# A change to a kernel

A Trainium2 kernel in raw Bass. Each change is traced through the code before it is run; then its result is given, and at the end why.

## The inputs

From the reference program:

~~~python
D_MODEL = 2048
BATCH = 1
SEQ = 256
DEPTH = 1
CONV_WIDTH = D_MODEL // 2
CONV_KERNEL = 31
SSM_WIDTH = D_MODEL // 2
SSM_GROUP = 16
SSM_GROUPS = SSM_WIDTH // SSM_GROUP
SSM_STATE = 64
N_BRANCHES = 2
IN_WIDTH = 2 * CONV_WIDTH + SSM_WIDTH + N_BRANCHES * D_MODEL
PEER_HEADS = 8
PEER_KEYS = 128
PEER_EXPERTS = PEER_KEYS * PEER_KEYS
PEER_QDIM = 256
PEER_HALF = PEER_QDIM // 2
PEER_TOPK = 16
PEER_TOKEN_BLOCK = 128
RMS_EPS = 1e-6
LN_EPS = 1e-5
DT_MIN = 1e-3
DT_MAX = 1e-1
DEPTH_2 = 2
CHUNK = 64
N_MIXERS = 2
EPS = 1e-6
A_HEADS = 16
A_HEAD_DIM = 128
A_INNER = A_HEADS * A_HEAD_DIM
CONV_K = 4
B_HEADS = 16
B_HEAD_DIM = 128
B_INNER = B_HEADS * B_HEAD_DIM
LEFT_CHUNKS = 8
BAND = (LEFT_CHUNKS + 1) * CHUNK
REL_CLIP = 256
_drawn_inputs = setup_inputs
def setup_inputs(seed=0):
    out = dict(first_inputs(seed))
    for name, value in second_inputs(seed + 1).items():
        if name != "x":
            out[name + "_2"] = value
    return out
def setup_inputs(seed=0):
    import zlib
    import numpy as np
    out = dict(_drawn_inputs(seed))
    spreads = {}
    factors = {'b_gate': 6.134,
     'conv_ln_b': 4.147,
     'ssm_a_re': 8.0,
     'ssm_b_re': 2.775,
     'ssm_b_im': 2.827,
     'ssm_c_re': 2.778,
     'ssm_c_im': 2.892,
     'norm_w_2': 3.129,
     'a_out_norm_w_2': 5.368,
     'b_q_norm_w_2': 8.0,
     'b_k_norm_w_2': 8.0}
    for name, (base, spread) in spreads.items():
        noise = np.random.default_rng([zlib.crc32(name.encode()), seed]).standard_normal(out[name].shape)
        drawn = base * np.exp(spread * noise) if base else spread * noise
        out[name] = __import__('jax').numpy.asarray(drawn.astype(out[name].dtype))
    for name, factor in factors.items():
        out[name] = (out[name] * factor).astype(out[name].dtype)
    return out
~~~

## The kernel

This version passes the check below. Parts that the changes do not touch are left out, as marked.

~~~python
from contextlib import ExitStack
import concourse.bass as bass
import concourse.mybir as mybir
import numpy as np
from concourse.alu_op_type import AluOpType as ALU
F32 = mybir.dt.float32
F32R = mybir.dt.float32r
U32 = mybir.dt.uint32
ACT = mybir.ActivationFunctionType
AX_X = mybir.AxisListType.X
P = 128
KB = 256
# ... lines 13 to 18 left out
def param_columns():
    at, cols = 0, {}
# ... lines 21 to 24 left out
        cols[name] = (at, n)
# ... lines 26 to 35 left out
    def add(name, start, n, k=2048):
# ... lines 37 to 75 left out
PLAN, FIRST = weight_plan()
NBLOCK = len(PLAN)
# ... lines 78 to 80 left out
def running(counts):
    out, total = [], 0
    for n in counts:
        total += n
        out.append(total)
# ... lines 86 to 97 stand in the diff
    global EMPTIED
    PAIR[stage] = len(EMPTIED)
# ... lines 100 to 110 left out
FREED = [EMPTIED[:i + 1].count(e) for i, e in enumerate(EMPTIED)]
LN_AFTER = 3
# ... lines 113 to 119 stand in the diff
            elif j == 4 and c - LN_AFTER in (1, 2):
                steps.append(("ln", 0, 2 * (c - LN_AFTER) - 1))
    steps += [("ssm", 8, j) for j in (4, 6, 8)]
    taps = [("conv", c, j) for c in range(PE_CHANNELS, 8, 2) for j in range(6)]
    due = {}
    for i, (n, s) in enumerate((n, s) for n in range(FIRST["glu"], FIRST["val"]) for s in (7, 15)):
        ready = taps and n >= FIRST["glu"] + 4 * (taps[0][1] // 2 + 1)
# ... lines 127 to 152 left out
def plan_cores(events, n_steps):
# ... lines 154 to 158 left out
        core = flight[state["turn"] % len(flight)]
# ... lines 160 to 181 left out
    half_steps, split = halves(), set()
    def call():
        mine = [x for x in next(half_steps, []) if x]
        split.update(x[1] for x in mine if x[0] == "half")
# ... lines 186 to 207 left out
def plan_delta():
    due, forced = {}, {}
    flight, ready, gated, done, split = [], [], [], set(), []
# ... lines 211 to 223 left out
        core = flight[turn % len(flight)]
# ... lines 225 to 277 left out
        self.engine, self.sem, self.n = engine, semaphore, 0
    def wrote(self, instruction):
        instruction.then_inc(self.sem, 1)
        self.n += 1
    def settle(self, but=0):
        self.engine.wait_ge(self.sem, self.n - but)
def build(nc, x, consts, params, weights, bcT, keysT, u_tab, v_tab, a_small, rel_rev, out):
    D, T, NCH = 2048, 256, 16
    TAPS, TAPS_A = 31, 4
# ... lines 287 to 293 left out
    NSLOT, NSLOT_A, NHI, BLOCK = 5, 4, 3, 2048
# ... lines 295 to 297 left out
    def sem(name):
        return ctx.enter_context(nc.semaphore(name))
    ps = ctx.enter_context(nc.psum_tensor("ps", [P, 8, 512], F32))
# ... lines 301 to 310 left out
    def at(kb, *shape, dtype=F32):
        n = int(np.prod(shape))
        if dtype == F32:
            base, size = (0, LOW) if kb < LOW else (LOW, 206 - LOW)
        else:
            base, size = kb, n / KB
        first = int((kb - base) * KB)
        assert first + n <= size * KB, (kb, shape)
        v = place(base, size, dtype)[:, first:first + n]
        if len(shape) == 1:
            return v
        names = "abcd"[:len(shape)]
        sizes = {k: s for k, s in zip(names[1:], shape[1:])}
        return v.rearrange(f"p ({' '.join(names)}) -> p {' '.join(names)}", **sizes)
    def rat(kb, *shape):
        return at(kb, *shape, dtype=F32R)
# ... lines 327 to 332 left out
    def Pm(name, k=0, n=1):
        a = PCOL[name][0] + k
        return par[:, a:a + n]
    ident, ones, upto = C("ident"), C("ones"), C("upto")
    def slot(n):
        return n % NSLOT_A if n < N_A else (n - N_A) % NSLOT
    def loads(n):
        if n < N_A:
            return n // NSLOT_A + 1
        return (n - N_A) // NSLOT + 1 + (N_A // NSLOT_A if slot(n) < NSLOT_A else 0)
    def w_raw(n):
        return at(8 * slot(n), BLOCK)
    def w_lo(n):
        return rat(8 * slot(n), BLOCK)
    def w_hi(n):
# ... lines 348 to 354 stand in the diff
    squares_at = [at(128, NCH, T), at(177, NCH, T), at(145, NCH, T)]
    uT = at(96, 8, T)
    glu = at(104, 8, T + TAPS - 1)
    conv_hi, conv_lo, conv = rat(185, 8, T), rat(113, 8, T), at(113, 8, T)
# ... lines 359 to 362 left out
    co = at(181, 10, NJ)
# ... lines 364 to 374 stand in the diff
    side, sg = at(169, 2, 2, T), at(173, 2, 2, T)
# ... lines 376 to 394 left out
    route = [at(191 + t / 2, NSEL) for t in range(2)]
# ... lines 396 to 401 stand in the diff
    raw = [at(146, 2, T + 3), at(148.25, 2, T + 3)]
# ... lines 403 to 417 left out
    w_loaded = [sem(f"w_loaded{i}") for i in range(NSLOT)]
# ... lines 419 to 424 left out
    act_wrote, dve_wrote, pool_wrote = sem("act_wrote"), sem("dve_wrote"), sem("pool_wrote")
    w_hi_done, w_lo_dve, w_lo_pool = sem("w_hi_done"), sem("w_lo_dve"), sem("w_lo_pool")
    gemm_done, acc_free_act, acc_free_dve = sem("gemm_done"), sem("acc_free_act"), sem("acc_free_dve")
    xT_transposed = sem("xT_transposed")
    squared, ssq_done, root_done = sem("squared"), sem("ssq_done"), sem("root_done")
    h_scaled, h_hi_done = sem("h_scaled"), sem("h_hi_done")
    h_lo_dve, h_lo_pool = sem("h_lo_dve"), sem("h_lo_pool")
    coef_act, coef_dve = sem("coef_act"), sem("coef_dve")
    conv_tapped, conv_hi_done, conv_lo_done = sem("conv_tapped"), sem("conv_hi_done"), sem("conv_lo_done")
# ... lines 434 to 440 stand in the diff
    expert_done, gate_neg, gate_exp, route_done = sem("expert_done"), sem("gate_neg"), sem("gate_exp"), sem("route_done")
# ... lines 442 to 445 left out
    tile_r2, tile_scaled, tile_hi = sem("tile_r2"), sem("tile_scaled"), sem("tile_hi")
    tile_lo_dve, tile_lo_pool = sem("tile_lo_dve"), sem("tile_lo_pool")
# ... lines 448 to 466 left out
    te, ve, se, ge, sy = nc.tensor, nc.vector, nc.scalar, nc.gpsimd, nc.sync
# ... lines 468 to 548 left out
    def tensor_program():
        def mm(out_, lhsT, rhs, start=True, stop=True):
            return te.matmul(out_, lhsT, rhs, start=start, stop=stop, skip_group_check=True)
        def passes(out_, w, x_, start, stop):
            mm(out_, w[0], x_[0], start, False)
            mm(out_, w[0], x_[1], False, False)
            return mm(out_, w[1], x_[0], False, stop)
# ... lines 556 to 563 left out
        def block(n):
            if LO_DVE[n]:
                te.wait_ge(w_lo_dve, LO_DVE[n])
            if LO_POOL[n]:
                te.wait_ge(w_lo_pool, LO_POOL[n])
            width = PLAN[n][3]
            return tuple(v.rearrange("p (k n) -> p k n", n=width) for v in (w_hi(n), w_lo(n)))
# ... lines 571 to 581 stand in the diff
                        acc = acc_bank(pair)
# ... lines 583 to 590 stand in the diff
                            last.then_inc(gemm_done, 1)
                        if tick is not None:
                            tick(m, c * kn + k)
                    f += 1
                    if f % 2 == 0:
                        if after_pair is not None:
                            after_pair(f // 2 - 1)
                        pair += 1
            return pair
        def sum_squares(r, i):
            te.wait_ge(squared, 8 * r + i + 1)
            for half in range(2):
                c = 2 * i + half
                last = mm(ps[:, 3, 0:T], ones, squares_at[r][:, c, :], c == 0, c == NCH - 1)
            if i == 7:
                last.then_inc(ssq_done, 1)
# ... lines 607 to 618 stand in the diff
                te.wait_ge(x_loaded[i // 4], 16)
            acc_free(i)
            acc = acc_bank(i)
            for half in range(2):
                c = 2 * i + half
                for t in range(2):
                    last = te.transpose(acc[:, half, t * P:(t + 1) * P], x_tok[:, t, c * P:(c + 1) * P], ident)
            last.then_inc(xT_transposed, 1)
            if i:
# ... lines 628 to 638 stand in the diff
                te.wait_ge(y_added, LN_AFTER + 1)
# ... lines 640 to 649 left out
        def inputs(c):
# ... lines 651 to 655 left out
                te.wait_ge(acc_free_act, FREED[PAIR["u"] + 3])
                for plane in range(2):
                    for i in range(4):
                        rows = slice(32 * i, 32 * i + 32)
                        last = mm(bank4[:, plane, i, :], bT[rows, plane, :], uT[rows, c, :])
                last.then_inc(bu_done, 1)
        def outputs(c):
                if c in (LN_AFTER, LN_AFTER + 1):
                    te.wait_ge(ln_act, 1 if c == LN_AFTER else 3)
                if c:
                    te.wait_ge(y_added, c)
# ... lines 667 to 678 stand in the diff
                convolution_mean(j)
            elif kind == "ssm":
                ssm(c, j)
        def branch_tick(n, s):
# ... lines 683 to 687 left out
        def convolution(i):
            acc_free(PAIR["taps", i])
            te.wait_ge(acc_free_dve, FREED[PAIR["glu", i]])
            acc = acc_bank(PAIR["taps", i])
            for half in range(2):
                c = 2 * i + half
                for k in range(TAPS):
# ... lines 695 to 697 left out
                    last = mm(acc[:, half, :], dw_diag[:, b % 2, k % 8, :], glu[:, c, k:k + T], k == 0, k == TAPS - 1)
# ... lines 699 to 708 stand in the diff
        def z_ready(k):
# ... lines 710 to 722 left out
        linear(FIRST["w_out"], PAIR["w_out"], 16, 16, (merged_hi, merged_lo), merged_ready, add_x,
               after_pair=squares_behind(1))
# ... lines 725 to 747 left out
        def finish_tile(t, j):
            if j < 4:
                pair = PAIR["tile"] + 4 * t + j
                te.wait_ge(peer_copied, 4 * t + j + 1)
                acc_free(pair)
                for i in range(4):
                    c = 4 * j + i
                    last = te.transpose(ps[:, pair % 3, i * P:(i + 1) * P], peer_tok[:, t, c * P:(c + 1) * P], ident)
                last.then_inc(tile_turned, 1)
            elif j == 4:
                sums = ps[:, 3, 0:2 * P].rearrange("p (a n) -> p a n", a=2)
                te.wait_ge(scores_copied, 16)
                if t:
                    te.wait_ge(tile_r2, t)
                for c in range(NCH):
                    te.wait_ge(tile_sq, 4 * t + c // 4 + 1)
                    last = mm(sums, ones, tile_squares[t][:, :, c, :], c == 0, c == NCH - 1)
                last.then_inc(tile_ssq, 1)
        def peer_step(kind, t, h, j):
# ... lines 767 to 770 left out
            else:
                finish_tile(t, j)
# ... lines 773 to 779 stand in the diff
                peer_step(*step)
# ... lines 781 to 795 left out
        for j in range(13):
# ... lines 797 to 806 stand in the diff
            for k in range(NCH):
                last = passes(ps[0:32, 4, 0:T], (small_hi[:, k, :], small_lo[:, k, :]),
# ... lines 809 to 824 left out
        def delta_step(p, j):
# ... lines 826 to 901 left out
            elif j == 28:
                te.wait_ge(c_vc[p % 2], 4 * (p // 2) + 3)
                te.wait_ge(o_sq, p + 1)
                mm(ps[:, b1, :], ones, d.sqb[:, 0:2, :]).then_inc(o_sum, 1)
# ... lines 906 to 909 left out
        def delta_tick(n, s):
            if (n, s) == (FIRST["a_in"] + 2, 7):
                decay_turn()
            forced_steps(DELTA_DUE.get((n, s), ()), delta_step)
# ... lines 914 to 920 stand in the diff
            elif (p, part) == (0, 1):
# ... lines 922 to 960 left out
        def attention_step(p, j):
# ... lines 962 to 983 left out
            elif j == 7:
# ... lines 985 to 987 left out
                te.wait_ge(acc_free_act, b_ready(p, "v"))
# ... lines 989 to 995 left out
        def attention_tick(n, s):
# ... lines 997 to 999 left out
        n = FIRST["b_in"]
# ... lines 1001 to 1007 stand in the diff
                for half in range(2):
                    w = block(n + half)
# ... lines 1010 to 1047 left out
    def scalar_program():
        link = Link(se, act_wrote)
        def split(n, j):
            if j == 0:
                se.wait_ge(w_loaded[slot(n)], 16 * loads(n))
                if n >= NHI:
# ... lines 1054 to 1061 stand in the diff
                for c in range(BLOCK // kn // P):
                    for k in range(kn):
                        split_tick(m, c * kn + k)
                        if tick is not None:
                            tick(m, c * kn + k)
                    f += 1
                    if f % 2 == 0:
                        if evacuate is not None:
                            se.wait_ge(gemm_done, DONE_AT[m])
                            evacuate(f // 2 - 1, acc_bank(pair), pair)
                        pair += 1
            return pair
        def square(r, i):
            cs = slice(2 * i, 2 * i + 2)
            se.activation(squares_at[r][:, cs], xT[:, cs], ACT.Square).then_inc(squared, 1)
        def rms(r):
# ... lines 1078 to 1087 stand in the diff
                se.wait_ge(cw_done, c - 1)
# ... lines 1089 to 1097 left out
            square(0, i)
# ... lines 1099 to 1107 stand in the diff
        linear(FIRST["u"], PAIR["u"], 8, 16, evac_u)
        se.activation(dt_, Pm("log_dt", 0, NJ), ACT.Exp).then_inc(coef_act, 1)
# ... lines 1110 to 1113 left out
        se.activation(c_, th, ACT.Sin, scale=0.5).then_inc(coef_act, 1)
        def layer_norm(j):
            if j == 0:
                se.wait_ge(ln_summed, 1)
                se.activation(mean, ps[:, 3, 0:T], ACT.Copy, scale=1.0 / 1024).then_inc(ln_act, 1)
# ... lines 1119 to 1141 left out
        def branch_tick(n, s):
# ... lines 1143 to 1157 left out
        def taps_done_by_products(i):
# ... lines 1159 to 1167 left out
            last.then_inc(acc_free_act, 1)
        def evac_gates(first):
            def evac(i, acc, pair):
                f = first + 2 * i
                se.activation(gates[:, f, :], acc[:, 0, :], ACT.Sigmoid, bias=Pm("b_gate", f))
# ... lines 1173 to 1179 stand in the diff
            linear(n, PAIR["glu", q], 2, 16, None, branch_tick)
            linear(n + 2, PAIR["glu", q] + 1, 2, 16, evac_glu(q), branch_tick)
# ... lines 1182 to 1189 left out
        for h in range(2):
            cs = slice(4 * h, 4 * h + 4)
            se.activation(z_hi[:, cs], z_f32[:, cs], ACT.Copy).then_inc(z_hi_done, 1)
# ... lines 1193 to 1203 left out
        n, pair = FIRST["val"], PAIR["val"]
# ... lines 1205 to 1232 left out
        def finish_tile(t, j):
            cols = slice(t * P, (t + 1) * P)
            squares = tile_squares[t]
            sums = ps[:, 3, 0:2 * P].rearrange("p (a n) -> p a n", a=2)
            if j < 4:
                se.wait_ge(acc_free_dve, FREED[PAIR["tile"] + 4 * t + j])
                cs = slice(4 * j, 4 * j + 4)
                se.activation(squares[:, 0, cs, :], xT[:, cs, cols], ACT.Square)
                for c in range(4 * j, 4 * j + 4):
                    last = se.activation(squares[:, 1, c, :], xT[:, c, cols], ACT.Square, scale=Pm("norm_final", c))
                last.then_inc(tile_sq, 1)
            elif j == 4:
                se.wait_ge(tile_ssq, t + 1)
                se.activation(squares[:, 0, 0, :], sums[:, 0, :], ACT.Sqrt, scale=1.0 / D,
                              bias=Pm("eps_rms")).then_inc(tile_root, 1)
# ... lines 1248 to 1258 stand in the diff
            elif kind == "tokens":
# ... lines 1260 to 1262 left out
        def route_tick(n, s):
# ... lines 1264 to 1285 left out
        for n in range(NGROUP):
# ... lines 1287 to 1295 left out
            if g == NGROUP // 2 - 1:
                if t == 0:
                    se.wait_ge(scores_done, 16)
                for b in range(4):
# ... lines 1300 to 1303 left out
                    se.activation(peer_tok[:, t, 512 * b:512 * (b + 1)], ps[:, 4 + b, :],
                                  ACT.Copy).then_inc(peer_copied, 1)
# ... lines 1306 to 1316 stand in the diff
                se.wait_ge(ab_added, 1)
# ... lines 1318 to 1322 left out
                se.activation(neg_a, Pm("a_log", 0, NH), ACT.Exp).then_inc(decay_act, 1)
# ... lines 1324 to 1389 left out
        def half_step(done, last_block, p):
            cs = slice(2 * p, 2 * p + 2)
# ... lines 1392 to 1402 left out
        def delta_tick(n, s):
# ... lines 1404 to 1409 left out
        n, pair = FIRST["a_in"], PAIR["a_in"]
# ... lines 1411 to 1460 left out
        def attention_tick(n, s):
# ... lines 1462 to 1488 left out
        for m, (g, kq) in enumerate(OUT_ORDER):
            n = FIRST["b_out"] + m
            attention_steps(ATTN_FORCED["out", n])
            for t in range(2):
# ... lines 1493 to 1496 left out
                if kq == 3:
# ... lines 1498 to 1501 left out
                    se.activation(y[i % 4], ps[:, ((0, 1), (2, 7))[g % 2][t], :], ACT.Copy).then_inc(y_copied, 1)
    def vector_program():
# ... lines 1504 to 1514 stand in the diff
            for m in range(n, n + n_blocks):
                for c in range(BLOCK // kn // P):
                    for k in range(kn):
                        split_tick(m, c * kn + k)
                        if tick is not None:
                            tick(m, c * kn + k)
                    f += 1
                    if f % 2 == 0:
                        if evacuate is not None:
                            ve.wait_ge(gemm_done, DONE_AT[m])
                            evacuate(f // 2 - 1, acc_bank(pair), pair)
                        pair += 1
            return pair
        def stt(out_, a, s, b, op0, op1):
            return ve.scalar_tensor_tensor(out=out_, in0=a, scalar=s, in1=b, op0=op0, op1=op1)
        def rms(r, gains):
            root = squares_at[r][:, 0, :]
            ve.wait_ge(root_done, r + 1)
            link.wrote(ve.reciprocal(root, root))
# ... lines 1534 to 1552 stand in the diff
        a_re, a_im = Pm("a_re", 0, NJ), Pm("a_im", 0, NJ)
# ... lines 1554 to 1560 left out
        for i, part in enumerate(TWO_PI):
            ve.wait_ge(coef_dve, 4 + i)
            stt(th, n_, -part, th, ALU.mult, ALU.add).then_inc(coef_dve, 1)
# ... lines 1564 to 1609 left out
        def layer_norm(j):
# ... lines 1611 to 1615 left out
            elif j >= 2:
# ... lines 1617 to 1625 left out
                for c0 in (0, 4):
                    ve.wait_ge(conv_hi_done, c0 // 4 + 1)
                    ve.tensor_tensor(conv_lo[:, c0:c0 + 4], conv[:, c0:c0 + 4], conv_hi[:, c0:c0 + 4],
                                     ALU.subtract).then_inc(conv_lo_done, 1)
        def ssm(c, j):
            if j == 6 and c:
                ve.wait_ge(y_done, c)
                stt(uT[:, c - 1, :], uT[:, c - 1, :], Pm("ssm_d", c - 1), ps[:, 3, 0:T], ALU.mult,
                    ALU.add).then_inc(y_added, 1)
            if c < 8:
# ... lines 1636 to 1642 stand in the diff
                for plane in range(2):
# ... lines 1644 to 1648 left out
            if j == 6:
                kr, ki = (wide(k[:, 4 * c:4 * c + 4].unsqueeze(2), [P, 4, 32]) for k in (k_re, k_im))
                ve.wait_ge(bc_loaded[c % 2], 16 * (c // 2 + 1))
                if c:
                    ve.wait_ge(y_done, c)
# ... lines 1654 to 1658 left out
                link.wrote(ve.tensor_tensor(cnew[1], cT[:, 0], ki, ALU.mult))
# ... lines 1660 to 1670 stand in the diff
                ve.wait_ge(phase_done, c + 1)
# ... lines 1672 to 1698 left out
            elif j == 5:
# ... lines 1700 to 1703 left out
                link.settle()
# ... lines 1705 to 1714 stand in the diff
            elif kind == "ln":
# ... lines 1716 to 1718 left out
        def branch_tick(n, s):
            if (n, s) in BRANCH_DUE:
                branch(*BRANCH_DUE[n, s])
        def evac_glu(q):
            def evac(i, acc, pair):
                ve.wait_ge(acc_free_act, FREED[pair])
# ... lines 1725 to 1739 left out
        for h in range(2):
            cs = slice(4 * h, 4 * h + 4)
# ... lines 1742 to 1750 left out
        def evac_wgate(q):
            def evac(i, acc, pair):
# ... lines 1753 to 1760 left out
                ve.tensor_tensor(merged_lo[:, f:f + 2], merged[:, f:f + 2], merged_hi[:, f:f + 2],
                                 ALU.subtract).then_inc(merged_lo_done, 1)
            return evac
        n, pair = FIRST["val"], PAIR["val"]
        for q in range(4):
            pair = linear(n, pair, 2, 8, evac_val(q))
            pair = linear(n + 2, pair, 2, 8, evac_wgate(q))
# ... lines 1768 to 1773 stand in the diff
                link.wrote(ve.max(out=o, in_=values))
# ... lines 1775 to 1822 left out
        def finish_tile(t, j):
# ... lines 1824 to 1830 stand in the diff
                ve.wait_ge(tile_turned, 4 * t + j + 1)
                ve.tensor_tensor(d, d, ps[:, pair % 3, :].rearrange("p (i n) -> p i n", i=4),
# ... lines 1833 to 1862 stand in the diff
            elif kind == "tile":
                finish_tile(t, j)
        def route_tick(n, s):
# ... lines 1866 to 1883 left out
        for n in range(NGROUP):
            for step in ROUTE_GROUP[n]:
# ... lines 1886 to 1898 stand in the diff
        def decays(j):
            if j == 0:
# ... lines 1901 to 1904 left out
                stt(gy_, gx_, -1.0, gx_, ALU.mult, ALU.min).then_inc(decay_dve, 1)
# ... lines 1906 to 1909 left out
                stt(gx_, gx_, 0.0, gy_, ALU.max, ALU.add).then_inc(decay_dve, 1)
# ... lines 1911 to 2012 left out
        def half_step(base, p):
            if p % 2 == 0:
                cs = slice(2 * p, 2 * p + 2)
                ve.wait_ge(half_hi, 2 * base + p + 1)
                ve.tensor_tensor(o_lo[:, cs], o32[:, cs], o_hi[:, cs], ALU.subtract).then_inc(half_lo_dve, 1)
# ... lines 2018 to 2024 left out
                    half_step(0, p)
# ... lines 2026 to 2031 stand in the diff
            pair = linear(n, pair, 2, 16, None if part == 3 else evac_qkv(p, part), delta_tick)
# ... lines 2033 to 2088 left out
        def attention_tick(n, s):
# ... lines 2090 to 2103 left out
    def gpsimd_program():
# ... lines 2105 to 2115 stand in the diff
                for s in range(16):
                    split_tick(m, s)
                    if tick is not None:
                        tick(m, s)
# ... lines 2120 to 2131 stand in the diff
            if j == 0:
                if c == 0:
                    ge.wait_ge(coef_dve, 10)
                elif c >= 2:
                    ge.wait_ge(demod_done, c - 1)
# ... lines 2137 to 2159 left out
        def branch_tick(n, s):
# ... lines 2161 to 2176 left out
        def v_gathers(n):
# ... lines 2178 to 2180 left out
            for i in range(GRP):
                k = g * GRP + i
                if n:
                    ge.wait_ge(v_summed, 4 * (n - 1) + i + 1)
# ... lines 2185 to 2192 left out
        cols = slice(P, 2 * P)
# ... lines 2194 to 2204 stand in the diff
        def delta_step(p, j):
            d = delta[p]
            if j == 3:
                ge.wait_ge(c_exp, 2 * p + 2)
                ge.tensor_tensor(d.E, d.E, wide(upto.unsqueeze(1), [P, NE, P]), ALU.mult).then_inc(c_tri, 1)
            elif j == 4:
                ge.wait_ge(c_a, p + 1)
                masked(p, 0)
            elif j == 6:
                ge.wait_ge(c_z[p % 2], 7 * (p // 2) + 1)
# ... lines 2215 to 2219 left out
        def half_step(base, p):
            if p % 2:
                cs = slice(2 * p, 2 * p + 2)
# ... lines 2223 to 2234 left out
        ticks(FIRST["a_in"], FIRST["a_out"] - FIRST["a_in"], lambda m, s: delta_steps(DELTA_DUE.get((m, s), ())))
# ... lines 2236 to 2298 left out
    for plane, (b, c) in enumerate(((L("ssm_b_re"), L("ssm_c_re")), (L("ssm_b_im"), L("ssm_c_im")))):
# ... lines 2300 to 2328 left out
~~~

## The check

Each version is built for the chip and then run in the instruction-level simulator with its race detector on. The run must end, and the outputs must be finite and agree with the reference within bounds. A version can fail by a data race, a semaphore race, a deadlock, NaN or inf, wrong values, a read of memory that it has not written, or a refusal by the build. The simulator fills memory that was never written with NaN and refuses most reads of bytes that still belong to an earlier tile.

## Change 1, to the kernel above

~~~diff
--- before.py
+++ after.py
@@ -86,12 +86,15 @@
     return out
 MARKS = [min(2, width // P) for _, _, _, width in PLAN]
 DONE_AT = running(MARKS)
+def whole(n):
+    return n < FIRST["conv"] or n in (FIRST["w_q"], FIRST["a_in"], FIRST["b_in"])
 def pool_quarters(n):
-    return 2 if FIRST["glu"] + 4 <= n - 2 < FIRST["val"] else 1
+    return 2 if n - 2 < FIRST["val"] else 1
 POOLQ = [pool_quarters(n) for n in range(NBLOCK)]
-LO_POOL = running(POOLQ)
-LO_DVE = running(4 - q for q in POOLQ)
-TAPS_AFTER = {2: 0, 3: 1}
+SPLIT = running(0 if whole(n) else 1 for n in range(NBLOCK))
+LO_POOL = running(0 if whole(n) else POOLQ[n] for n in range(NBLOCK))
+LO_DVE = running(0 if whole(n) else 4 - POOLQ[n] for n in range(NBLOCK))
+TAPS_AFTER = {}
 PE_CHANNELS = 2 * len(TAPS_AFTER)
 EMPTIED, PAIR = "", {}
 def accumulators(stage, engines):
@@ -113,7 +116,7 @@
 def plan_branches():
     steps = []
     for c in range(8):
-        for j in range(9):
+        for j in (0, 1, 2, 3, 4, 5, 6, 8):
             steps.append(("ssm", c, j))
             if j == 8 and c - LN_AFTER in (0, 1):
                 steps.append(("ln", 0, 2 * (c - LN_AFTER)))
@@ -348,7 +351,9 @@
         return rat(40 + 8 * (n % NHI), BLOCK)
     def quarter(j):
         return slice(j * QUARTER, (j + 1) * QUARTER)
-    hT_hi, hT_lo, hT = rat(64, NCH, T), rat(80, NCH, T), at(80, NCH, T)
+    hT_hi, hT_lo = rat(64, NCH, T), rat(80, NCH, T)
+    h32 = [at(80, NCH, T), at(152, NCH, T), at(112, NCH, T)]
+    tile32 = at(112, 2, NCH, P)
     xT = at(96, NCH, T)
     identr = rat(195.5, P)
     x_tok = at(112, 2, D)
@@ -364,11 +369,11 @@
     (dt_, r_, th, n_, s_, c_, k_re, k_im, m2, tmp) = (co[:, i, :] for i in range(10))
     HALF = T // 2
     phase = [at(153, 2, 4, HALF), at(157, 2, 4, HALF)]
-    work, turned = [at(161, 2, 4, T), at(169, 2, 4, T)], at(32, 2, 4, T)
+    work, turned = [at(161, 2, 4, T), at(169, 2, 4, T)], [at(32, 2, 4, T), at(64, 2, 4, T)]
     phase_tmp = at(177, 2, 4, HALF // 2)
     carry = at(184.75, 2, 2, 4)
     bc_sb = [at(193, 2, 2, P), at(182.25, 2, 2, P)]
-    cnew = [at(184.25, 4, 32), at(195, 4, 32)]
+    cnew = [at(184.25, 4, 32), at(195, 4, 32), at(72, 4, 32)]
     z_hi, z_lo, z_f32 = rat(104, 8, T), rat(96, 8, T), at(96, 8, T)
     x_tok2 = at(153, 2, D)
     merged_hi, merged_lo, merged = rat(64, NCH, T), rat(121, NCH, T), at(121, NCH, T)
@@ -396,6 +401,7 @@
     dots = [at(192 + t / 2, NSEL) for t in range(2)]
     coef = [at(193 + t / 2, NSEL) for t in range(2)]
     tile_squares = [at(40, 2, NCH, P), at(136, 2, NCH, P)]
+    tile_gain, tile_inverse = at(189.25, NCH), at(194.5, P)
     o_hi, o_lo, o32 = rat(64, NCH, T), rat(112, NCH, T), at(112, NCH, T)
     a_zg = [at(128 + 2 * i, 2, T) for i in range(3)]
     qkv = [at(134, 6, T), at(140, 6, T)]
@@ -434,7 +440,7 @@
     tap_diag, tap_used = sem("tap_diag"), sem("tap_used")
     ln_summed, ln_act, ln_centered, ln_scaled = sem("ln_summed"), sem("ln_act"), sem("ln_centered"), sem("ln_scaled")
     bu_done, cw_done, modulated, phase_done = sem("bu_done"), sem("cw_done"), sem("modulated"), sem("phase_done")
-    demod_done, ssm_out, y_done, y_added = sem("demod_done"), sem("ssm_out"), sem("y_done"), sem("y_added")
+    demod_done, y_done, y_added = sem("demod_done"), sem("y_done"), sem("y_added")
     z_hi_done, z_lo_done = sem("z_hi_done"), sem("z_lo_done")
     merged_sum, merged_hi_done, merged_lo_done = sem("merged_sum"), sem("merged_hi_done"), sem("merged_lo_done")
     scores_done, scores_copied, scores_ranked = sem("scores_done"), sem("scores_copied"), sem("scores_ranked")
@@ -571,11 +577,18 @@
         def acc_free(pair):
             if pair >= 3:
                 te.wait_ge(acc_free_act if EMPTIED[pair - 3] == "A" else acc_free_dve, FREED[pair - 3])
-        def linear(n, pair, n_blocks, kn, x_, ready=None, tail=None, tick=None, after_pair=None):
+        def linear(n, pair, n_blocks, kn, x_, ready=None, tail=None, tick=None, after_pair=None, entire=None,
+                   halves_ready=None):
             per_block = BLOCK // kn // P
             f = 0
             for m in range(n, n + n_blocks):
-                w = block(m)
+                if whole(m):
+                    te.wait_ge(w_loaded[slot(m)], 16 * loads(m))
+                    w = w_raw(m).rearrange("p (k n) -> p k n", n=P)
+                else:
+                    w = block(m)
+                    if f == 1 and halves_ready is not None:
+                        halves_ready()
                 for c in range(per_block):
                     if f % 2 == 0:
                         acc_free(pair)
@@ -583,8 +596,11 @@
                     for k in range(kn):
                         if f == 0 and ready is not None:
                             ready(k)
-                        last = passes(acc[:, f % 2, :], [v[:, k, c * P:(c + 1) * P] for v in w],
-                                      [v[:, k, :] for v in x_], k == 0, k == kn - 1 and tail is None)
+                        if whole(m):
+                            last = mm(acc[:, f % 2, :], w[:, k, :], entire(k), k == 0, k == kn - 1)
+                        else:
+                            last = passes(acc[:, f % 2, :], [v[:, k, c * P:(c + 1) * P] for v in w],
+                                          [v[:, k, :] for v in x_], k == 0, k == kn - 1 and tail is None)
                         if k == kn - 1:
                             if tail is not None:
                                 last = tail(f, acc[:, f % 2, :])
@@ -607,12 +623,15 @@
         def h_ready(r):
             def wait(k):
                 if k % 4 == 0:
-                    g = k // 4
-                    if g % 2 == 0:
-                        te.wait_ge(h_lo_dve, 2 * r + g // 2 + 1)
-                    else:
-                        te.wait_ge(h_lo_pool, 2 * r + g // 2 + 1)
+                    te.wait_ge(h_scaled, 4 * r + k // 4 + 1)
             return wait
+        def h_halves_ready(r):
+            def wait():
+                te.wait_ge(h_lo_dve, 2 * r)
+                te.wait_ge(h_lo_pool, 2 * r)
+            return wait
+        def h_entire(r):
+            return lambda k: h32[r][:, k, :]
         te.wait_ge(const_loaded, 16)
         for i in range(8):
             if i % 4 == 0:
@@ -628,11 +647,12 @@
                 sum_squares(0, i - 1)
         sum_squares(0, 7)
         h_halves = (hT_hi, hT_lo)
-        linear(FIRST["u"], PAIR["u"], 8, 16, h_halves, h_ready(0))
+        linear(FIRST["u"], PAIR["u"], 8, 16, None, h_ready(0), entire=h_entire(0))
         def convolution_mean(j):
             if j == 0:
                 te.wait_ge(conv_tapped, 8 - PE_CHANNELS)
-                te.wait_ge(acc_free_act, FREED[PAIR["taps", len(TAPS_AFTER) - 1]])
+                if TAPS_AFTER:
+                    te.wait_ge(acc_free_act, FREED[PAIR["taps", len(TAPS_AFTER) - 1]])
                 te.wait_ge(y_added, LN_AFTER)
             else:
                 te.wait_ge(ln_act, 2)
@@ -667,12 +687,13 @@
                 else:
                     te.wait_ge(root_done, 1)
                 te.wait_ge(cw_done, c + 1)
-                te.wait_ge(ssm_out, c + 1)
-                for plane in range(2):
+                te.wait_ge(demod_done, c + 1)
+                A, B = work[c % 2], turned[c % 2]
+                parts = ((cnew[0], A[:, 0]), (cnew[1], A[:, 1]), (cnew[1], B[:, 0]), (cnew[2], B[:, 1]))
+                for m, (w, v) in enumerate(parts):
                     for i in range(4):
                         rows = slice(32 * i, 32 * i + 32)
-                        last = mm(ps[rows, 3, 0:T], cnew[plane][:, i, :], work[c % 2][:, plane, i, :],
-                                  plane == 0, plane == 1)
+                        last = mm(ps[rows, 3, 0:T], w[:, i, :], v[:, i, :], m == 0, m == 3)
                 last.then_inc(y_done, 1)
         def branch(kind, c, j):
             if kind == "ln" and j in (0, 2):
@@ -699,10 +720,10 @@
                     if k % 8 == 7 or k == TAPS - 1:
                         last.then_inc(tap_used, 1)
         for q in range(4):
-            linear(FIRST["glu"] + 4 * q, PAIR["glu", q], 4, 16, h_halves, tick=branch_tick)
+            linear(FIRST["glu"] + 4 * q, PAIR["glu", q], 4, 16, None, tick=branch_tick, entire=h_entire(0))
             if q in TAPS_AFTER:
                 convolution(TAPS_AFTER[q])
-        linear(FIRST["gate1"], PAIR["gate1"], 32, 16, h_halves, tick=branch_tick)
+        linear(FIRST["gate1"], PAIR["gate1"], 32, 16, None, tick=branch_tick, entire=h_entire(0))
         linear(FIRST["conv"], PAIR["conv"], 8, 8, (conv_hi, conv_lo), conv_ready, tick=branch_tick)
         for step in BRANCH_REST:
             branch(*step)
@@ -773,7 +794,8 @@
         def route_tick(n, s):
             if (n, s) in ROUTE_DUE:
                 peer_step(*ROUTE_DUE[n, s])
-        linear(FIRST["w_q"], PAIR["w_q"], 16, 16, h_halves, h_ready(1), tick=route_tick)
+        linear(FIRST["w_q"], PAIR["w_q"], 16, 16, h_halves, h_ready(1), tick=route_tick, entire=h_entire(1),
+               halves_ready=h_halves_ready(1))
         for n in range(NGROUP):
             t, g = group_of(n)
             for step in ROUTE_GROUP[n]:
@@ -797,10 +819,10 @@
             finish_tile(1, j)
         def tile_ready(k):
             if k % 4 == 0:
-                g = k // 4
-                te.wait_ge(tile_lo_dve, 4 + g // 2 + 1)
-                if g % 2:
-                    te.wait_ge(tile_lo_pool, g // 2 + 1)
+                te.wait_ge(tile_scaled, 4 + k // 4 + 1)
+        def tile_halves_ready():
+            te.wait_ge(tile_lo_dve, 6)
+            te.wait_ge(tile_lo_pool, 2)
         def decay_product():
             te.wait_ge(small_lo_done, 1)
             te.wait_ge(peer_copied, 8)
@@ -914,7 +936,9 @@
         n = FIRST["a_in"]
         pair = PAIR["a_in"]
         for p, part in A_ORDER:
-            pair = linear(n, pair, 2, 16, h_halves, tile_ready if n == FIRST["a_in"] else None, tick=delta_tick)
+            at_first = n == FIRST["a_in"]
+            pair = linear(n, pair, 2, 16, h_halves, tile_ready if at_first else None, tick=delta_tick,
+                          entire=lambda k: tile32[:, :, k, :], halves_ready=tile_halves_ready if at_first else None)
             n += 2
             if (p, part) == (0, 0):
                 decay_product()
@@ -1001,7 +1025,9 @@
         for p, part in b_linears:
             pair = B_PAIR[p, part]
             if part != "v":
-                linear(n, pair, 2, 16, h_halves, h_ready(2) if n == FIRST["b_in"] else None, tick=attention_tick)
+                at_first = n == FIRST["b_in"]
+                linear(n, pair, 2, 16, h_halves, h_ready(2) if at_first else None, tick=attention_tick,
+                       entire=h_entire(2), halves_ready=h_halves_ready(2) if at_first else None)
             else:
                 acc_free(pair)
                 acc_free(pair + 1)
@@ -1054,8 +1080,9 @@
                     se.wait_ge(gemm_done, DONE_AT[n - NHI])
             se.activation(w_hi(n)[:, quarter(j)], w_raw(n)[:, quarter(j)], ACT.Copy).then_inc(w_hi_done, 1)
         def split_tick(n, s):
-            if s % 4 == 0 and n + 2 < (FIRST["a_in"] if n < FIRST["a_in"] else NBLOCK):
-                split(n + 2, s // 4)
+            m = n + 2
+            if s % 4 == 0 and m < (FIRST["a_in"] if n < FIRST["a_in"] else NBLOCK) and not whole(m):
+                split(m, s // 4)
         def linear(n, pair, n_blocks, kn, evacuate=None, tick=None):
             f = 0
             for m in range(n, n + n_blocks):
@@ -1078,10 +1105,10 @@
             se.wait_ge(ssq_done, r + 1)
             se.activation(squares_at[r][:, 0, :], ps[:, 3, 0:T], ACT.Sqrt, scale=1.0 / D,
                           bias=Pm("eps_rms")).then_inc(root_done, 1)
-            for g in range(4):
+            for g in range(4 if r else 0):
                 cs = slice(4 * g, 4 * g + 4)
                 se.wait_ge(h_scaled, 4 * r + g + 1)
-                se.activation(hT_hi[:, cs], hT[:, cs], ACT.Copy).then_inc(h_hi_done, 1)
+                se.activation(hT_hi[:, cs], h32[r][:, cs], ACT.Copy).then_inc(h_hi_done, 1)
         def load_bc(c):
             if c >= 2:
                 se.wait_ge(bu_done, c - 1)
@@ -1099,9 +1126,6 @@
         se.wait_ge(const_loaded, 16)
         se.activation(identr, ident, ACT.Copy)
         se.wait_ge(params_loaded, 16)
-        for n in range(2):
-            for j in range(4):
-                split(n, j)
         rms(0)
         def evac_u(i, acc, pair):
             se.activation(uT[:, 2 * i:2 * i + 2, :], acc, ACT.Copy).then_inc(acc_free_act, 1)
@@ -1173,7 +1197,7 @@
                 se.activation(gates[:, f + 1, :], acc[:, 1, :], ACT.Sigmoid,
                               bias=Pm("b_gate", f + 1)).then_inc(acc_free_act, 1)
             return evac
-        for b in range(2):
+        for b in range(2 if TAPS_AFTER else 0):
             diagonals_of_taps(b)
         for q in range(4):
             n = FIRST["glu"] + 4 * q
@@ -1248,11 +1272,11 @@
                 se.wait_ge(tile_r2, t + 1)
                 root2 = squares[:, 1, 0, :]
                 se.activation(root2, root2, ACT.Sqrt, scale=1.0 / D, bias=Pm("eps_rms")).then_inc(tile_root, 1)
-            elif j >= 9:
-                g = j - 9
+            elif j < 9:
+                g = j - 5
                 cs = slice(4 * g, 4 * g + 4)
                 se.wait_ge(tile_scaled, 4 * t + g + 1)
-                se.activation(hT_hi[:, cs, cols], hT[:, cs, cols], ACT.Copy).then_inc(tile_hi, 1)
+                se.activation(hT_hi[:, cs, cols], tile32[:, t, cs, :], ACT.Copy).then_inc(tile_hi, 1)
         def peer_step(kind, t, h, j):
             if kind == "route":
                 routing(t, h, j)
@@ -1306,11 +1330,10 @@
         se.dma_start(small_w, a_small).then_inc(small_loaded, 16)
         for j in range(13):
             finish_tile(1, j)
+        for j in range(4):
+            split(FIRST["a_in"] + 1, j)
         se.wait_ge(small_loaded, 16)
         se.activation(small_hi, small_w, ACT.Copy).then_inc(small_hi_done, 1)
-        for n in range(FIRST["a_in"], FIRST["a_in"] + 2):
-            for j in range(4):
-                split(n, j)
         ab = ps[:, 4, 0:64].rearrange("p (t s h) -> p h t s", t=2, s=2)
         def decays(j):
             if j == 0:
@@ -1504,11 +1527,11 @@
         link = Link(ve, dve_wrote)
         def split(m, j):
             q = quarter(j)
-            ve.wait_ge(w_hi_done, 4 * m + j + 1)
+            ve.wait_ge(w_hi_done, 4 * (SPLIT[m] - 1) + j + 1)
             ve.tensor_tensor(w_lo(m)[:, q], w_raw(m)[:, q], w_hi(m)[:, q], ALU.subtract).then_inc(w_lo_dve, 1)
         def split_tick(n, s):
             m, j = n + 2, s // 4
-            if s % 4 == 0 and m < (FIRST["a_in"] if n < FIRST["a_in"] else NBLOCK) and j >= POOLQ[m]:
+            if s % 4 == 0 and m < (FIRST["a_in"] if n < FIRST["a_in"] else NBLOCK) and j >= POOLQ[m] and not whole(m):
                 split(m, j)
         def linear(n, pair, n_blocks, kn, evacuate=None, tick=None):
             f = 0
@@ -1534,19 +1557,16 @@
             link.settle()
             for g in range(4):
                 for c in range(4 * g, 4 * g + 4):
-                    last = stt(hT[:, c, :], xT[:, c, :], Pm(gains, c), root, ALU.mult, ALU.mult)
+                    last = stt(h32[r][:, c, :], xT[:, c, :], Pm(gains, c), root, ALU.mult, ALU.mult)
                 last.then_inc(h_scaled, 1)
-                if g % 2 == 0:
-                    cs = slice(4 * g, 4 * g + 4)
-                    ve.wait_ge(h_hi_done, 4 * r + g + 1)
-                    ve.tensor_tensor(hT_lo[:, cs], hT[:, cs], hT_hi[:, cs], ALU.subtract).then_inc(h_lo_dve, 1)
+            for g in (0, 2) if r else ():
+                cs = slice(4 * g, 4 * g + 4)
+                ve.wait_ge(h_hi_done, 4 * (r - 1) + g + 1)
+                ve.tensor_tensor(hT_lo[:, cs], h32[r][:, cs], hT_hi[:, cs], ALU.subtract).then_inc(h_lo_dve, 1)
         for i in range(8):
             ve.wait_ge(xT_transposed, i + 1)
             ve.tensor_copy(xT[:, 2 * i:2 * i + 2, :], acc_bank(i)).then_inc(acc_free_dve, 1)
         ve.wait_ge(params_loaded, 16)
-        for n in range(2):
-            for j in range(POOLQ[n], 4):
-                split(n, j)
         ve.wait_ge(acc_free_dve, 8)
         rms(0, "norm_mix")
         linear(FIRST["u"], PAIR["u"], 8, 16)
@@ -1636,7 +1656,7 @@
                 space(c, j)
         def space(c, j):
             cT = bc_sb[c % 2][:, 1].rearrange("p q (i n) -> p q i n", i=4)
-            E, A, B = phase[c % 2], work[c % 2], turned
+            E, A, B = phase[c % 2], work[c % 2], turned[c % 2]
             cosb, sinb = (wide(E[:, i].unsqueeze(1), [P, 2, 4, HALF]) for i in range(2))
             h0, h1 = slice(0, HALF), slice(HALF, T)
             def scans(h):
@@ -1660,11 +1680,10 @@
                 link.settle()
                 link.wrote(ve.tensor_tensor(cT[:, 0], cT[:, 1], kr, ALU.mult))
                 link.settle()
+                ve.tensor_scalar(cnew[2], cnew[0], -1.0, None, ALU.mult)
                 stt(cnew[1], cnew[1], -1.0, cT[:, 0], ALU.mult, ALU.subtract).then_inc(cw_done, 1)
             elif j == 1:
                 bank4 = ps[:, 4:8, :].rearrange("p i (q t) -> p q i t", q=2)
-                if c:
-                    ve.wait_ge(ssm_out, c)
                 if c >= 2:
                     ve.wait_ge(y_done, c - 1)
                 ve.wait_ge(bu_done, c + 1)
@@ -1705,10 +1724,6 @@
                 for h in (h0, h1):
                     last = ve.tensor_tensor(B[:, :, :, h], B[:, :, :, h], sinb, ALU.mult)
                 last.then_inc(demod_done, 1)
-            elif j == 7:
-                ve.wait_ge(demod_done, c + 1)
-                ve.tensor_tensor(A[:, 0], A[:, 0], B[:, 1], ALU.subtract)
-                ve.tensor_tensor(A[:, 1], A[:, 1], B[:, 0], ALU.add).then_inc(ssm_out, 1)
         def branch(kind, c, j):
             if kind == "conv":
                 convolution(c, j)
@@ -1768,6 +1783,7 @@
             n += 4
         linear(FIRST["w_out"], PAIR["w_out"], 16, 16)
         rms(1, "norm_ffn")
+        link.wrote(ve.tensor_tensor(tile_gain, Pm("norm_final", 0, NCH), Pm("norm2a", 0, NCH), ALU.mult))
         def top16(values, vals_out, idx_out):
             for r in range(2):
                 o, ix = vals_out[:, 8 * r:8 * r + 8], idx_out[:, 8 * r:8 * r + 8]
@@ -1824,7 +1840,7 @@
             cols = slice(t * P, (t + 1) * P)
             x_ = xT[:, :, cols]
             sums = ps[:, 3, 0:2 * P].rearrange("p (a n) -> p a n", a=2)
-            root, root2 = tile_squares[t][:, 0, 0, :], tile_squares[t][:, 1, 0, :]
+            root, root2 = tile_inverse, tile_squares[t][:, 1, 0, :]
             if j < 4:
                 pair = PAIR["tile"] + 4 * t + j
                 d = x_[:, 4 * j:4 * j + 4]
@@ -1833,30 +1849,35 @@
                                  ALU.add).then_inc(acc_free_dve, 1)
             elif j == 4:
                 ve.wait_ge(tile_root, 2 * t + 1)
-                link.wrote(ve.reciprocal(root, root))
+                link.settle()
+                link.wrote(ve.reciprocal(root, tile_squares[t][:, 0, 0, :]))
                 link.settle()
                 link.wrote(ve.tensor_tensor(root2, sums[:, 1, :], root, ALU.mult))
                 link.settle()
                 ve.tensor_tensor(root2, root2, root, ALU.mult).then_inc(tile_r2, 1)
             elif j < 9:
-                for c in range(4 * (j - 5), 4 * (j - 5) + 4):
-                    last = stt(x_[:, c, :], x_[:, c, :], Pm("norm_final", c), root, ALU.mult, ALU.mult)
-                link.wrote(last)
-            else:
-                g = j - 9
-                cs = slice(4 * g, 4 * g + 4)
+                g = j - 5
                 if g == 0:
                     ve.wait_ge(tile_root, 2 * t + 2)
                     ve.wait_ge(gemm_done, DONE_AT[FIRST["a_in"] - 1])
                     link.wrote(ve.reciprocal(root2, root2))
                     link.settle()
+                    link.wrote(ve.tensor_tensor(root2, root2, root, ALU.mult))
+                    link.settle()
                 for c in range(4 * g, 4 * g + 4):
-                    last = stt(hT[:, c, cols], x_[:, c, :], Pm("norm2a", c), root2, ALU.mult, ALU.mult)
+                    last = stt(tile32[:, t, c, :], x_[:, c, :], tile_gain[:, c:c + 1], root2, ALU.mult, ALU.mult)
                 last.then_inc(tile_scaled, 1)
-                if t == 0 or g % 2 == 0:
-                    ve.wait_ge(tile_hi, 4 * t + g + 1)
-                    ve.tensor_tensor(hT_lo[:, cs, cols], hT[:, cs, cols], hT_hi[:, cs, cols],
-                                     ALU.subtract).then_inc(tile_lo_dve, 1)
+                if t == 0:
+                    tile_low(t, g)
+            else:
+                for c in range(4 * (j - 9), 4 * (j - 9) + 4):
+                    last = stt(x_[:, c, :], x_[:, c, :], Pm("norm_final", c), root, ALU.mult, ALU.mult)
+                link.wrote(last)
+        def tile_low(t, g):
+            cols, cs = slice(t * P, (t + 1) * P), slice(4 * g, 4 * g + 4)
+            ve.wait_ge(tile_hi, 4 * t + g + 1)
+            ve.tensor_tensor(hT_lo[:, cs, cols], tile32[:, t, cs, :], hT_hi[:, cs, cols],
+                             ALU.subtract).then_inc(tile_lo_dve, 1)
         def peer_step(kind, t, h, j):
             if kind == "route":
                 routing(t, h, j)
@@ -1886,13 +1907,14 @@
                 peer_step(*step)
             if n + 1 < NGROUP:
                 u_dots(n + 1)
-        for j in range(13):
+        for j in range(9):
             finish_tile(1, j)
+        for g in (0, 2):
+            tile_low(1, g)
+        for j in range(POOLQ[FIRST["a_in"] + 1], 4):
+            split(FIRST["a_in"] + 1, j)
         ve.wait_ge(small_hi_done, 1)
         ve.tensor_tensor(small_lo, small_w, small_hi, ALU.subtract).then_inc(small_lo_done, 1)
-        for n in range(FIRST["a_in"], FIRST["a_in"] + 2):
-            for j in range(POOLQ[n], 4):
-                split(n, j)
         for r in raw:
             link.wrote(ve.memset(r[:, :, 0:TAPS_A - 1], 0.0))
         ab = ps[:, 4, 0:64].rearrange("p (t s h) -> p h t s", t=2, s=2)
@@ -2026,6 +2048,8 @@
         def delta_tick(n, s):
             if (n, s) == (FIRST["a_in"] + 2, 11):
                 decays(0)
+            elif s == 14 and 0 <= n - FIRST["a_in"] - 4 < 4:
+                finish_tile(1, 9 + n - FIRST["a_in"] - 4)
             delta_steps(DELTA_DUE.get((n, s), ()))
         n, pair = FIRST["a_in"], PAIR["a_in"]
         for p, part in A_ORDER:
@@ -2105,11 +2129,11 @@
         link = Link(ge, pool_wrote)
         def split_tick(n, s):
             m, j = n + 2, s // 4
-            if s % 4 == 0 and m < (FIRST["a_in"] if n < FIRST["a_in"] else NBLOCK) and j < POOLQ[m]:
+            if s % 4 == 0 and m < (FIRST["a_in"] if n < FIRST["a_in"] else NBLOCK) and j < POOLQ[m] and not whole(m):
                 split(m, j)
         def split(m, j):
             q = quarter(j)
-            ge.wait_ge(w_hi_done, 4 * m + j + 1)
+            ge.wait_ge(w_hi_done, 4 * (SPLIT[m] - 1) + j + 1)
             ge.tensor_tensor(w_lo(m)[:, q], w_raw(m)[:, q], w_hi(m)[:, q], ALU.subtract).then_inc(w_lo_pool, 1)
         def ticks(n, n_blocks, tick=None):
             for m in range(n, n + n_blocks):
@@ -2120,12 +2144,8 @@
         def rms(r):
             for g in (1, 3):
                 cs = slice(4 * g, 4 * g + 4)
-                ge.wait_ge(h_hi_done, 4 * r + g + 1)
-                ge.tensor_tensor(hT_lo[:, cs], hT[:, cs], hT_hi[:, cs], ALU.subtract).then_inc(h_lo_pool, 1)
-        for n in range(2):
-            for j in range(POOLQ[n]):
-                split(n, j)
-        rms(0)
+                ge.wait_ge(h_hi_done, 4 * (r - 1) + g + 1)
+                ge.tensor_tensor(hT_lo[:, cs], h32[r][:, cs], hT_hi[:, cs], ALU.subtract).then_inc(h_lo_pool, 1)
         ticks(FIRST["u"], 8)
         def fill_phase(c, j):
             E = phase[c % 2]
@@ -2194,11 +2214,10 @@
         for g in (1, 3):
             cs = slice(4 * g, 4 * g + 4)
             ge.wait_ge(tile_hi, 4 + g + 1)
-            ge.tensor_tensor(hT_lo[:, cs, cols], hT[:, cs, cols], hT_hi[:, cs, cols],
+            ge.tensor_tensor(hT_lo[:, cs, cols], tile32[:, 1, cs, :], hT_hi[:, cs, cols],
                              ALU.subtract).then_inc(tile_lo_pool, 1)
-        for n in range(FIRST["a_in"], FIRST["a_in"] + 2):
-            for j in range(POOLQ[n]):
-                split(n, j)
+        for j in range(POOLQ[FIRST["a_in"] + 1]):
+            split(FIRST["a_in"] + 1, j)
         def masked(p, l):
             d = delta[p]
             ge.tensor_tensor(d.Am, d.A, level(l), ALU.mult).then_inc(c_am[p % 2], 1)
~~~

### Trace

1. Hunks in order.
   - Plan: `whole(n)`, `SPLIT`, `LO_POOL`/`LO_DVE` skip whole blocks, `pool_quarters` wider, `TAPS_AFTER = {}`.
   - `plan_branches`: ssm step 7 dropped.
   - Buffers: `h32` at 80, 152, 112 KB; `tile32` at 112; `turned` doubled (32, 64); third `cnew` at 72; `tile_gain` at 189.25; `tile_inverse` at 194.5.
   - `ssm_out` deleted.
   - PE: raw fp32 matmul for whole blocks, new `h_ready`, `halves_ready`, four-product y in bank 3, mean wait made conditional, `tile_ready` on `tile_scaled`.
   - ACT: no split for whole blocks, no high half for r = 0, tile high half at j 5..8, split of `a_in + 1` only.
   - DVE: the same skips, `h32`, `cnew[2]`, `tile_gain`, reordered `finish_tile`, deferred norm_final scaling.
   - Pool: the same skips, `rms(0)` gone, `tile32` source.

2. Split counts. Do the engines agree? ACT, DVE and Pool all test `not whole(m)` with m = n + 2. The first split block is conv: SPLIT = 1, so the wait is `4 * 0 + j + 1`, and `w_hi_done` is 0 before it. A middle case is w_q: at n = w_q - 2 nothing is issued, at n = w_q - 1 block w_q + 1 is split, and SPLIT did not move at w_q. At the boundary, ticks below a_in stop at a_in - 1, a_in is whole, a_in + 1 is split by hand on three engines, and tick a_in takes a_in + 2. b_in is skipped everywhere. LO sums add 4 - q and q per split block, so `block(n)` is exact.

3. Raw weights. Can the loader overwrite a raw block while PE reads it, now that no `w_lo` wait covers it? `w_lo(n)` is `rat(8 * slot(n), BLOCK)`, the same bytes as `w_raw(n)`. PE always read that slot to the end of its product, so a correct loader already had to wait for PE. The loader's lines are left out. PE itself waits `w_loaded[slot(m)], 16 * loads(m)`.

4. kn = 16 gives per_block = 1 and w = [P, 16, 128]; every whole block (u, glu, gate1, gate0, w_q, a_in, b_in) has kn = 16. Index c is unused and is always 0. Both operands are plain fp32. For a_in the moving operand is `tile32[:, :, k, :]`, [P, 2, 128], against a [P, 256] output. Is a grouped rhs against a flat output accepted? `mm(ps[:, b1, :], ones, d.sqb[:, 0:2, :])` already pairs a flat 512-column output with a grouped rhs. Stepping is within a partition, and 256 columns fit a bank.

5. `h_ready`. DVE increments `h_scaled` four times per r; the waits are 4r + 1..4r + 4. For r = 0 no half is built and none is read: u, glu and gate1 all pass `None` with `entire`. For r = 1, `h_hi_done` runs 1..4, DVE waits 1 and 3, Pool 2 and 4. `h_halves_ready(1)` wants 2 and 2, at f == 1, the second block, before its matmuls. For r = 2 the waits are 5..8, and 4 and 4. All are reached. ACT needs only `h_scaled`, so no cycle forms.

6. Bytes of `h32`. Each is 4096 words, 16 KB. `h32[1]` is 152..168: `x_tok2` (153..169) is last read by PE in w_out, and `rms(1)` follows all of those through gemm_done, squares, `ssq_done` and `root_done`. `squares_at[1]` is 177..193 and `tile_squares[1]` is 136..152, both disjoint. `h32[2]` is 112..128, over `o_lo`, which PE finished before the last squares of r = 2. Its squares are at 145..161. Whether peer or attention buffers touch 152..168 or 112..128 is in lines left out.

7. Ssm algebra. Formerly y = c0(A0 - B1) + c1(A1 + B0). Now `parts` give c0A0 + c1A1 + c1B0 + c2B1, with `cnew[2]` = -`cnew[0]`: equal. Flags: start only at m = 0, stop at m = 3. Start per row group is `m == 0` for each 32-row quadrant, and each quadrant clears its own bits, as the Trainium skill's "PSUM — Partial Sum Buffer" states for trn2.

8. Is `cnew[2]` complete when PE reads it? It precedes the increment of `cw_done` on the same strict FIFO engine. Its input `cnew[0]` was last written before three `link.settle()` calls. Overwriting waits `y_done, c` at j == 6, which also covers the third buffer.

9. Removed `ssm_out` waits. `work[c % 2]` and `turned[c % 2]` at c = 2 are freed by `y_done, c - 1` = 1, PE's finish of c = 0. At c = 1 nothing used buffer 1. At c = 7 the wait is 6, meaning c = 5 is finished: exact. PE now waits `demod_done, c + 1`, incremented by the last B product, after A's work. `turned[1]` is 64..72 and `cnew[2]` 72..72.5, inside the old `hT_hi`, which stage 0 no longer writes; w_hi ends at 64. `merged_hi` comes later. What lets slot 4 be loaded over `turned[0]` is left out; a wait on the deleted name would have had to change.

10. Step 7. DVE's only j == 7 branch is removed with it. The printed PE, ACT and Pool lines show no work at 7; their full bodies are not all printed.

11. No PE taps. PE_CHANNELS = 0, so taps are c = 0, 2, 4, 6, 24 steps, ready from glu + 4, 8, 12, 16, each after its glu group. The mean waits `conv_tapped, 8`, after 32 ssm steps. There are 112 slots up to val. If ready taps go first they finish near glu + 19 and the mean comes near glu + 28; under strict alternation both meet around slot 56, where the old plan also met exactly (12 taps, 36 steps by slot 48). The placing lines are left out. `PAIR["taps", ...]` is guarded, and so are the diagonals.

12. Tile norm. Formerly h = (x·root·gf)·g2/rms2. Now `root2` is multiplied by `root`, and `tile_gain` = gf·g2 gives the same. `tile_gain` is written after `root_done`, so PE has finished with `squares_at[1]` there, and it is settled long before use. `tile_scaled` reaches 8, PE waits 5..8; `tile_hi` reaches 8; `tile_lo_dve` is 4 + 2 = 6 and `tile_lo_pool` 2, exactly `tile_halves_ready`. `decay_product` comes after two blocks, so the halves are ready.

13. Deferred scaling. Could `root` be lost before blocks a_in + 4..7? `raw` at 146 and `qkv` at 134 overwrite `tile_squares[1]` (136..152), but `root` is now `tile_inverse` at 194.5..195, between `coef` (ends 194) and `cnew[1]` (195). Tile 1's write to it follows the added `link.settle()`, after tile 0's j 9..12. Ticks s == 14 run j = 9, 10, 11, 12 once each, before a_out adds to `xT`.

14. Weighing. No printed line fails. The riskiest new access is PE reading `turned` and `work` directly, closed by `te.wait_ge(demod_done, c + 1)` and `ve.wait_ge(y_done, c - 1)`. Remaining risk is unseen buffer overlap at 112, 152, 189.25 or 194.5, and the tap plan. The forecast is a pass.

Verdict before the run: it passes the check (chance of passing: 73 in 100).

### Result

The version passed the check. It also gave the right result on a Trainium2 chip.

## Why change 1 passed

A near version failed with a data race:

~~~text
RaceCondition: Single-core race (core 0)
READ(float32_at_0) without proper synchronization with prior op WRITE(float32_at_0) which is DVE instruction #89, but this READ is only synchronized with DVE instructions through #88.
Prior Instruction I-19258 : DVE TensorScalarPtr wait:S[dve_wrote]>=30 out=[dt.float32@float32_at_0_set+33344:[[36352, 128], [1, 128]]] in=[dt.float32@float32_at_0_set+30784:[[36352, 128], [1, 128]], -1] op0=AluOpType.mult reverse0=False op1=AluOpType.bypass reverse1=False apply_transpose=False is_tensor_scalar_addr=False is_scalar_tensor_tensor=False is_tensor_tensor_scan=False negate_second_output=False 
[cut]
~~~

From that version to this one:

~~~diff
--- before.py
+++ after.py
@@ -374,5 +374,5 @@
     carry = at(184.75, 2, 2, 4)
     bc_sb = [at(193, 2, 2, P), at(182.25, 2, 2, P)]
-    cnew = [at(184.25, 4, 32), at(195, 4, 32), at(194.25, 4, 32)]
+    cnew = [at(184.25, 4, 32), at(195, 4, 32), at(72, 4, 32)]
     z_hi, z_lo, z_f32 = rat(104, 8, T), rat(96, 8, T), at(96, 8, T)
     x_tok2 = at(153, 2, D)
~~~

The easiest place to break was the home of the third coefficient tile, `cnew[2]`. DVE writes it with `ve.tensor_scalar(cnew[2], cnew[0], -1.0, None, ALU.mult)`, directly before the `stt` that reads `cT[:, 0]`, with no settle between them.

`at(72, 4, 32)` keeps this right. The tile takes 72 to 72.5 KB, above `turned[1]` (64 to 72). It lies in the old `hT_hi` range, which `for g in range(4 if r else 0):` leaves unwritten for r = 0.

The near version used `at(194.25, 4, 32)`, 194.25 to 194.75 KB. `bc_sb[0]` spans 193 to 195, and its C half, `cT`, spans 194 to 195. The message's writer, I-19258, multiplies from word 30784 to word 33344 of a region with rows of 36352 words. That is 142 KB, so the base is 64 KB: 184.25 (`cnew[0]`) to 194.25 (`cnew[2]`). The reader is cut; likely it is the following `stt` on `cT[:, 0]` (194 to 194.5). That fits "only synchronized with DVE instructions through #88".

The message gives the deciding rule: a read must be synchronized with the prior write, here on one engine. The VectorE page agrees for the chip. A settle would not have saved the near version's product in `cT[:, 0]`, half of which (194.25 to 194.5) that write replaces (not run).

The trace in hindsight. Step 9 decided it: it put `cnew[2]` at 72..72.5, clear of `turned[1]` and in bytes that stage 0 no longer writes. Step 8 closed the order of its write against PE, but never compared it with the neighbouring read of `cT[:, 0]`, which is where the near version broke. Steps 3, 6, 9, 10, 11 and 13 rested partly on left-out lines: the loader, peer and attention buffers, the full ssm bodies, tap placing and the later use of `xT`. The simulator pass settles those doubts for the checker, and the correct chip result is separate evidence that the values came out right.

To carry over. When a change adds a scratch tile to a hand-placed SBUF map, add up its start and end against every tile live in that stage, including operands that the next instruction on the same engine reads.
